# Upper-part weight rounding taken off the scalar engine for all split weights after q0 and k0

A Trainium2 kernel in raw Bass, reviewed for correctness before it was run.

## The reference

~~~python
import math
import jax, jax.numpy as jnp
from jax import lax
import numpy as np
D_MODEL = 1024
BATCH = 1
SEQ = 512
DEPTH = 1
CHUNK = 64
Q_BLOCK = 128
PLE_DIM = 256
D_MIX = D_MODEL
D_ATTN = D_MIX // 2
D_CONV = D_MIX - D_ATTN
N_HEADS_A = 4
HEAD_DIM_V = D_ATTN // N_HEADS_A
HEAD_DIM_QK = HEAD_DIM_V // 2
CONV_WIDTH = 3
N_IN_PARTS = 8
D_IN = 4 * D_ATTN + 4 * D_CONV
EPS = 1e-6
SUBLN_EPS = 1e-5
def rms_norm(x, gain, eps=EPS):
    xf = x.astype(jnp.float32)
    y = xf * lax.rsqrt(jnp.mean(xf * xf, axis=-1, keepdims=True) + eps)
    return (y * gain.astype(jnp.float32)).astype(x.dtype)
def alibi_slopes(n_heads):
    return jnp.exp2(-8.0 * jnp.arange(1, n_heads + 1, dtype=jnp.float32) / n_heads)
def diff_attention(q, k, v, lam, slopes):
    seq = q.shape[1]
    scale = HEAD_DIM_QK ** -0.5
    outs = []
    for q0 in range(0, seq, Q_BLOCK):
        k_end = q0 + Q_BLOCK
        t = jnp.arange(q0, k_end)
        s = jnp.arange(k_end)
        scores = jnp.einsum('bqhmd,bkhmd->bhmqk', q[:, q0:k_end], k[:, :k_end]).astype(jnp.float32) * scale
        dist = jnp.abs(t[:, None] - s[None, :]).astype(jnp.float32)
        allowed = (s[None, :] // CHUNK) <= (t[:, None] // CHUNK)
        bias = jnp.where(allowed[None], -slopes[:, None, None] * dist[None], -jnp.inf)
        probs = jax.nn.softmax(scores + bias[None, :, None], axis=-1)
        weights = probs[:, :, 0] - lam * probs[:, :, 1]
        outs.append(jnp.einsum('bhqk,bkhd->bqhd', weights.astype(v.dtype), v[:, :k_end]))
    return jnp.concatenate(outs, axis=1)
def first_inputs(seed: int = 0) -> dict:
    key = jax.random.key(seed)
    ks = jax.random.split(key, 16)
    f32 = jnp.float32
    x = jax.random.normal(ks[0], (BATCH, SEQ, D_MODEL), f32)
    p = jax.random.normal(ks[1], (DEPTH, BATCH, SEQ, PLE_DIM), f32)
    pre_norm_gain = 1.0 + 0.02 * jax.random.normal(ks[2], (DEPTH, D_MODEL), f32)
    w_in = jax.random.normal(ks[3], (DEPTH, D_MODEL, D_IN), f32) * D_MODEL ** -0.5
    lambda_q1 = 0.1 * jax.random.normal(ks[4], (DEPTH, HEAD_DIM_QK), f32)
    lambda_k1 = 0.1 * jax.random.normal(ks[5], (DEPTH, HEAD_DIM_QK), f32)
    lambda_q2 = 0.1 * jax.random.normal(ks[6], (DEPTH, HEAD_DIM_QK), f32)
    lambda_k2 = 0.1 * jax.random.normal(ks[7], (DEPTH, HEAD_DIM_QK), f32)
    subln_gain = 1.0 + 0.02 * jax.random.normal(ks[8], (DEPTH, HEAD_DIM_V), f32)
    conv_w = jax.random.normal(ks[9], (DEPTH, CONV_WIDTH, D_CONV), f32) * CONV_WIDTH ** -0.5
    w_out = jax.random.normal(ks[10], (DEPTH, D_MIX, D_MODEL), f32) * D_MIX ** -0.5
    post_norm_gain = 1.0 + 0.02 * jax.random.normal(ks[11], (DEPTH, D_MODEL), f32)
    w_ple_proj = jax.random.normal(ks[12], (DEPTH, PLE_DIM, D_MODEL), f32) * PLE_DIM ** -0.5
    ple_norm_gain = 1.0 + 0.02 * jax.random.normal(ks[13], (DEPTH, D_MODEL), f32)
    w_ple_gate = jax.random.normal(ks[14], (DEPTH, D_MODEL, D_MODEL), f32) * D_MODEL ** -0.5
    return {"x": x, "p": p, "pre_norm_gain": pre_norm_gain, "w_in": w_in,
            "lambda_q1": lambda_q1, "lambda_k1": lambda_k1, "lambda_q2": lambda_q2,
            "lambda_k2": lambda_k2, "subln_gain": subln_gain, "conv_w": conv_w,
            "w_out": w_out, "post_norm_gain": post_norm_gain, "w_ple_proj": w_ple_proj,
            "ple_norm_gain": ple_norm_gain, "w_ple_gate": w_ple_gate}
def first_block(x, p, pre_norm_gain, w_in, lambda_q1, lambda_k1, lambda_q2, lambda_k2,
              subln_gain, conv_w, w_out, post_norm_gain, w_ple_proj, ple_norm_gain, w_ple_gate):
    bsz, seq, _ = x.shape
    slopes = alibi_slopes(N_HEADS_A)
    for i in range(DEPTH):
        lambda_init = 0.8 - 0.6 * math.exp(-0.3 * i)
        h = rms_norm(x, pre_norm_gain[i])
        proj = h @ w_in[i]
        q, k, v, z_a, b_gate, c_gate, u, z_c = jnp.split(proj, N_IN_PARTS, axis=-1)
        q = q.reshape(bsz, seq, N_HEADS_A, 2, HEAD_DIM_QK)
        k = k.reshape(bsz, seq, N_HEADS_A, 2, HEAD_DIM_QK)
        v = v.reshape(bsz, seq, N_HEADS_A, HEAD_DIM_V)
        lam = (jnp.exp(jnp.sum((lambda_q1[i] * lambda_k1[i]).astype(jnp.float32)))
               - jnp.exp(jnp.sum((lambda_q2[i] * lambda_k2[i]).astype(jnp.float32)))
               + lambda_init)
        attn = diff_attention(q, k, v, lam, slopes)
        attn = rms_norm(attn, subln_gain[i], SUBLN_EPS) * (1.0 - lambda_init)
        attn = attn.reshape(bsz, seq, D_ATTN) * jax.nn.silu(z_a)
        g = c_gate * u
        g_pad = jnp.pad(g, ((0, 0), (CONV_WIDTH - 1, 0), (0, 0)))
        conv = conv_w[i, 0] * g_pad[:, 0:seq]
        for j in range(1, CONV_WIDTH):
            conv = conv + conv_w[i, j] * g_pad[:, j:j + seq]
        conv_out = b_gate * conv * jax.nn.silu(z_c)
        mixed = jnp.concatenate([attn, conv_out], axis=-1) @ w_out[i]
        x = x + rms_norm(mixed, post_norm_gain[i])
        e = rms_norm(p[i] @ w_ple_proj[i], ple_norm_gain[i])
        x = x + jax.nn.sigmoid(x @ w_ple_gate[i]) * e
    return x
N_META = 16
MLA_HEADS = 8
MLA_Q_RANK = 384
MLA_KV_RANK = 256
MLA_NOPE = 128
MLA_ROPE = 64
MLA_V = 128
ROPE_HALF = MLA_ROPE // 2
ROPE_THETA = 10000.0
GLA_HEADS = 4
GLA_DK = D_MODEL // 2
GLA_DV = D_MODEL
GLA_HK = GLA_DK // GLA_HEADS
GLA_HV = GLA_DV // GLA_HEADS
GLA_GATE_RANK = 16
GLA_TAU = 16.0
GLA_CHUNK = 16
PEER_HEADS = 8
PEER_NKEYS = 128
PEER_EXPERTS = PEER_NKEYS * PEER_NKEYS
PEER_QDIM = 256
PEER_HALF = PEER_QDIM // 2
PEER_TOPK = 16
PEER_BLOCK = 16
SPLITS = (MLA_Q_RANK, MLA_KV_RANK, MLA_ROPE, GLA_DK, GLA_DK, GLA_DV, GLA_GATE_RANK, GLA_DV, D_MODEL, D_MODEL)
D_IN_2 = MLA_Q_RANK + MLA_KV_RANK + MLA_ROPE + 2 * GLA_DK + GLA_DV + GLA_GATE_RANK + GLA_DV + 2 * D_MODEL
def rmsnorm(x, g):
    x32 = x.astype(jnp.float32)
    y = x32 * lax.rsqrt(jnp.mean(x32 * x32, axis=-1, keepdims=True) + EPS)
    return (y * g.astype(jnp.float32)).astype(x.dtype)
def rope_tables(n):
    inv_freq = ROPE_THETA ** (-jnp.arange(ROPE_HALF, dtype=jnp.float32) / ROPE_HALF)
    ang = jnp.arange(n, dtype=jnp.float32)[:, None] * inv_freq[None, :]
    return jnp.cos(ang), jnp.sin(ang)
def rope(x, cos, sin):
    x32 = x.astype(jnp.float32)
    x1, x2 = x32[..., :ROPE_HALF], x32[..., ROPE_HALF:]
    return jnp.concatenate([x1 * cos - x2 * sin, x2 * cos + x1 * sin], axis=-1).astype(x.dtype)
def mla_branch(c_q, c_kv, k_pe, q_norm, w_uq, kv_norm, w_ukv, qn_nope, qn_pe, kn_nope, kn_pe, cos, sin, cid):
    B, L, _ = c_q.shape
    q = (rmsnorm(c_q, q_norm) @ w_uq).reshape(B, L, MLA_HEADS, MLA_NOPE + MLA_ROPE)
    kv = (rmsnorm(c_kv, kv_norm) @ w_ukv).reshape(B, L, MLA_HEADS, MLA_NOPE + MLA_V)
    q_nope = rmsnorm(q[..., :MLA_NOPE], qn_nope)
    q_pe = rope(rmsnorm(q[..., MLA_NOPE:], qn_pe), cos[:, None, :], sin[:, None, :])
    k_nope = rmsnorm(kv[..., :MLA_NOPE], kn_nope)
    v = kv[..., MLA_NOPE:]
    k_pe = rope(rmsnorm(k_pe, kn_pe), cos, sin)
    scale = (MLA_NOPE + MLA_ROPE) ** -0.5
    lp = cid.shape[0]
    nb = lp // Q_BLOCK
    pad = ((0, 0), (0, lp - L), (0, 0), (0, 0))
    qn_b = jnp.pad(q_nope, pad).reshape(B, nb, Q_BLOCK, MLA_HEADS, MLA_NOPE).transpose(1, 0, 2, 3, 4)
    qp_b = jnp.pad(q_pe, pad).reshape(B, nb, Q_BLOCK, MLA_HEADS, MLA_ROPE).transpose(1, 0, 2, 3, 4)
    cq_b = cid.reshape(nb, Q_BLOCK)
    cid_k = cid[:L]
    def attend(blk):
        qn, qp, cq = blk
        s = (jnp.einsum('bqhd,bkhd->bhqk', qn, k_nope) + jnp.einsum('bqhd,bkd->bhqk', qp, k_pe)).astype(jnp.float32) * scale
        mask = cid_k[None, :] <= cq[:, None]
        s = jnp.where(mask, s, -jnp.inf)
        w = jax.nn.softmax(s, axis=-1).astype(v.dtype)
        return jnp.einsum('bhqk,bkhd->bqhd', w, v)
    out = lax.map(attend, (qn_b, qp_b, cq_b))
    out = out.transpose(1, 0, 2, 3, 4).reshape(B, lp, MLA_HEADS * MLA_V)
    return out[:, :L]
def gla_branch(gq, gk, gv, ga, gg, w_a2, b_a, g_norm):
    B, L, _ = gq.shape
    nc = L // GLA_CHUNK
    q = gq.reshape(B, L, GLA_HEADS, GLA_HK) * (GLA_HK ** -0.5)
    k = gk.reshape(B, L, GLA_HEADS, GLA_HK)
    v = gv.reshape(B, L, GLA_HEADS, GLA_HV)
    log_a = jax.nn.log_sigmoid((ga @ w_a2 + b_a).astype(jnp.float32)) / GLA_TAU
    log_a = log_a.reshape(B, L, GLA_HEADS, GLA_HK)
    def to_chunks(t):
        return t.reshape(B, nc, GLA_CHUNK, GLA_HEADS, t.shape[-1]).transpose(1, 0, 3, 2, 4).astype(jnp.float32)
    tri = jnp.tril(jnp.ones((GLA_CHUNK, GLA_CHUNK), dtype=bool))
    def step(S, inp):
        qc, kc, vc, lac = inp
        bcum = jnp.cumsum(lac, axis=2)
        o_inter = jnp.einsum('bhcd,bhde->bhce', qc * jnp.exp(bcum), S)
        diff = bcum[:, :, :, None, :] - bcum[:, :, None, :, :]
        decay = jnp.exp(jnp.where(tri[None, None, :, :, None], diff, -jnp.inf))
        A = jnp.einsum('bhid,bhjd,bhijd->bhij', qc, kc, decay)
        o_intra = jnp.einsum('bhij,bhje->bhie', A, vc)
        b_last = bcum[:, :, -1]
        k_dec = kc * jnp.exp(b_last[:, :, None, :] - bcum)
        S = jnp.exp(b_last)[..., None] * S + jnp.einsum('bhcd,bhce->bhde', k_dec, vc)
        return S, o_inter + o_intra
    S0 = jnp.zeros((B, GLA_HEADS, GLA_HK, GLA_HV), jnp.float32)
    _, o = lax.scan(step, S0, (to_chunks(q), to_chunks(k), to_chunks(v), to_chunks(log_a)))
    o = o.transpose(1, 0, 3, 2, 4).reshape(B, L, GLA_HEADS, GLA_HV).astype(gq.dtype)
    o = rmsnorm(o, g_norm).reshape(B, L, GLA_DV)
    return o * jax.nn.silu(gg)
def peer_ffn(h, w_q, sub_keys, u_tab, v_tab):
    B, L, D = h.shape
    q = (h @ w_q).reshape(B, L, PEER_HEADS, 2, PEER_HALF)
    s = jnp.einsum('blhpd,pnd->blhpn', q, sub_keys).astype(jnp.float32)
    top_s, top_i = lax.top_k(s, PEER_TOPK)
    cand_s = top_s[..., 0, :, None] + top_s[..., 1, None, :]
    cand_i = top_i[..., 0, :, None] * PEER_NKEYS + top_i[..., 1, None, :]
    best_s, best_pos = lax.top_k(cand_s.reshape(B, L, PEER_HEADS, PEER_TOPK * PEER_TOPK), PEER_TOPK)
    idx = jnp.take_along_axis(cand_i.reshape(B, L, PEER_HEADS, PEER_TOPK * PEER_TOPK), best_pos, axis=-1)
    gate = jax.nn.softmax(best_s, axis=-1)
    nb = L // PEER_BLOCK
    def blocks(t):
        return t.reshape((B, nb, PEER_BLOCK) + t.shape[2:]).swapaxes(0, 1)
    def expert_block(inp):
        hb, ib, gb = inp
        u = u_tab[ib]
        act = jax.nn.gelu(jnp.einsum('bpd,bphkd->bphk', hb, u).astype(jnp.float32), approximate=False)
        coef = (act * gb).astype(hb.dtype)
        return jnp.einsum('bphk,bphkd->bpd', coef, v_tab[ib])
    out = lax.map(expert_block, (blocks(h), blocks(idx), blocks(gate)))
    return out.swapaxes(0, 1).reshape(B, L, D)
def second_inputs(seed: int = 0) -> dict:
    key = jax.random.key(seed)
    ks = jax.random.split(key, 24)
    f32 = jnp.float32
    def nrm(k, shape, fan_in):
        return jax.random.normal(k, shape, f32) * (fan_in ** -0.5)
    def gain(k, shape):
        return 1.0 + 0.02 * jax.random.normal(k, shape, f32)
    return {
        "x": jax.random.normal(ks[0], (BATCH, SEQ, D_MODEL), f32),
        "meta": jax.random.normal(ks[1], (N_META, D_MODEL), f32),
        "norm_mix": gain(ks[2], (DEPTH, D_MODEL)),
        "w_in": nrm(ks[3], (DEPTH, D_MODEL, D_IN_2), D_MODEL),
        "mla_q_norm": gain(ks[4], (DEPTH, MLA_Q_RANK)),
        "mla_w_uq": nrm(ks[5], (DEPTH, MLA_Q_RANK, MLA_HEADS * (MLA_NOPE + MLA_ROPE)), MLA_Q_RANK),
        "mla_kv_norm": gain(ks[6], (DEPTH, MLA_KV_RANK)),
        "mla_w_ukv": nrm(ks[7], (DEPTH, MLA_KV_RANK, MLA_HEADS * (MLA_NOPE + MLA_V)), MLA_KV_RANK),
        "qn_nope": gain(ks[8], (DEPTH, MLA_NOPE)),
        "qn_pe": gain(ks[9], (DEPTH, MLA_ROPE)),
        "kn_nope": gain(ks[10], (DEPTH, MLA_NOPE)),
        "kn_pe": gain(ks[11], (DEPTH, MLA_ROPE)),
        "gla_w_a2": nrm(ks[12], (DEPTH, GLA_GATE_RANK, GLA_DK), GLA_GATE_RANK),
        "gla_b_a": 0.1 * jax.random.normal(ks[13], (DEPTH, GLA_DK), f32),
        "gla_norm": gain(ks[14], (DEPTH, GLA_HV)),
        "w_o_mla": nrm(ks[15], (DEPTH, MLA_HEADS * MLA_V, D_MODEL), MLA_HEADS * MLA_V),
        "w_o_gla": nrm(ks[16], (DEPTH, GLA_DV, D_MODEL), GLA_DV),
        "w_out": nrm(ks[17], (DEPTH, D_MODEL, D_MODEL), D_MODEL),
        "norm_ffn": gain(ks[18], (DEPTH, D_MODEL)),
        "peer_w_q": nrm(ks[19], (DEPTH, D_MODEL, PEER_HEADS * PEER_QDIM), D_MODEL),
        "peer_keys": nrm(ks[20], (DEPTH, 2, PEER_NKEYS, PEER_HALF), PEER_HALF),
        "peer_u": nrm(ks[21], (DEPTH, PEER_EXPERTS, D_MODEL), D_MODEL),
        "peer_v": nrm(ks[22], (DEPTH, PEER_EXPERTS, D_MODEL), PEER_HEADS),
    }
def second_block(x, meta, norm_mix, w_in, mla_q_norm, mla_w_uq, mla_kv_norm, mla_w_ukv, qn_nope, qn_pe, kn_nope, kn_pe, gla_w_a2, gla_b_a, gla_norm, w_o_mla, w_o_gla, w_out, norm_ffn, peer_w_q, peer_keys, peer_u, peer_v):
    B = x.shape[0]
    h = jnp.concatenate([jnp.broadcast_to(meta.astype(x.dtype)[None], (B, N_META, D_MODEL)), x], axis=1)
    L = h.shape[1]
    lp = -(-L // Q_BLOCK) * Q_BLOCK
    pos = jnp.arange(lp)
    cid = jnp.where(pos < N_META, 0, 1 + (pos - N_META) // CHUNK)
    cos, sin = rope_tables(L)
    offsets = [int(o) for o in np.cumsum(SPLITS)[:-1]]
    for l in range(DEPTH):
        n = rmsnorm(h, norm_mix[l])
        parts = jnp.split(n @ w_in[l], offsets, axis=-1)
        c_q, c_kv, k_pe, gq, gk, gv, ga, gg, gate_a, gate_b = parts
        y_a = mla_branch(c_q, c_kv, k_pe, mla_q_norm[l], mla_w_uq[l], mla_kv_norm[l], mla_w_ukv[l], qn_nope[l], qn_pe[l], kn_nope[l], kn_pe[l], cos, sin, cid)
        y_b = gla_branch(gq, gk, gv, ga, gg, gla_w_a2[l], gla_b_a[l], gla_norm[l])
        mix = jax.nn.sigmoid(gate_a) * (y_a @ w_o_mla[l]) + jax.nn.sigmoid(gate_b) * (y_b @ w_o_gla[l])
        h = h + mix @ w_out[l]
        h = h + peer_ffn(rmsnorm(h, norm_ffn[l]), peer_w_q[l], peer_keys[l], peer_u[l], peer_v[l])
    return h[:, N_META:]
def setup_inputs(seed=0):
    out = dict(first_inputs(seed))
    for name, value in second_inputs(seed + 1).items():
        if name != "x":
            out[name + "_2"] = value
    return out
def reference(
    x, p, pre_norm_gain, w_in, lambda_q1, lambda_k1, lambda_q2, lambda_k2, subln_gain, conv_w,
    w_out, post_norm_gain, w_ple_proj, ple_norm_gain, w_ple_gate, meta_2, norm_mix_2, w_in_2,
    mla_q_norm_2, mla_w_uq_2, mla_kv_norm_2, mla_w_ukv_2, qn_nope_2, qn_pe_2, kn_nope_2,
    kn_pe_2, gla_w_a2_2, gla_b_a_2, gla_norm_2, w_o_mla_2, w_o_gla_2, w_out_2, norm_ffn_2,
    peer_w_q_2, peer_keys_2, peer_u_2, peer_v_2,
):
    x = first_block(
        x, p, pre_norm_gain, w_in, lambda_q1, lambda_k1, lambda_q2, lambda_k2, subln_gain,
        conv_w, w_out, post_norm_gain, w_ple_proj, ple_norm_gain, w_ple_gate,
    )
    return second_block(
        x, meta_2, norm_mix_2, w_in_2, mla_q_norm_2, mla_w_uq_2, mla_kv_norm_2, mla_w_ukv_2,
        qn_nope_2, qn_pe_2, kn_nope_2, kn_pe_2, gla_w_a2_2, gla_b_a_2, gla_norm_2, w_o_mla_2,
        w_o_gla_2, w_out_2, norm_ffn_2, peer_w_q_2, peer_keys_2, peer_u_2, peer_v_2,
    )
_drawn_inputs = setup_inputs
def setup_inputs(seed=0):
    import zlib
    import numpy as np
    out = dict(_drawn_inputs(seed))
    spreads = {}
    factors = {'lambda_k1': 2.709,
     'lambda_q2': 2.903,
     'subln_gain': 3.712,
     'post_norm_gain': 2.822,
     'ple_norm_gain': 4.058,
     'norm_mix_2': 3.971,
     'mla_q_norm_2': 8.0,
     'mla_kv_norm_2': 8.0,
     'qn_nope_2': 8.0,
     'qn_pe_2': 8.0,
     'kn_nope_2': 8.0,
     'kn_pe_2': 8.0,
     'gla_b_a_2': 3.8,
     'gla_norm_2': 22.13,
     'norm_ffn_2': 25.768}
    for name, (base, spread) in spreads.items():
        noise = np.random.default_rng([zlib.crc32(name.encode()), seed]).standard_normal(out[name].shape)
        drawn = base * np.exp(spread * noise) if base else spread * noise
        out[name] = __import__('jax').numpy.asarray(drawn.astype(out[name].dtype))
    for name, factor in factors.items():
        out[name] = (out[name] * factor).astype(out[name].dtype)
    return out
~~~

## The kernel before

This version passed the check below.

Parts that the change does not touch are left out, as marked.

~~~python
from contextlib import ExitStack
import numpy as np
import concourse.bass as bass
from concourse import mybir
F32 = mybir.dt.float32
BF16 = mybir.dt.bfloat16
F32R = mybir.dt.float32r
U32 = mybir.dt.uint32
ALU = mybir.AluOpType
ACT = mybir.ActivationFunctionType
AX_X = mybir.AxisListType.X
P = 128
D = 1024
KD = D // P
T = 512
TT = T // P
META = 16
TM = T + META
CHUNK = 64
NEG = -1e30
HA = 4
DQK = 64
SCALE_A = DQK ** -0.5
SLOPES = [2.0 ** (-8.0 * (h + 1) / HA) for h in range(HA)]
LAMBDA_INIT = 0.8 - 0.6
HM = 8
ROPE = 64
SCALE_M = (128 + ROPE) ** -0.5
HG = 4
HK = 128
HV = 256
TAU = 16.0
LEVELS = [64, 32, 16, 8, 4, 2, 1]
HP = 8
NKEYS = 128
TOPK = 16
EG = 4
GROUPS = NKEYS // EG
HALF = 64
PIECES = T // HALF
BEFORE, BESIDE = 11, 17
QUADS = T // 4
TWO = 128
KEPT = (1 + (1 - 4 / TWO) ** 0.5) / 2
TWO_SUM = 1 / TWO + (1 - KEPT) ** 2
SCALE = 128
GAIN = (SCALE - 1) / SCALE
TILES = EG * GROUPS
USLOT = (1, 2, 3, 5, 0, 4)
STORES = 4
LEAD = 3
HALVES = 2 * GROUPS
VSLOTS, CSLOTS = 6, 4
# ... lines 54 to 61 left out
CA, CB = 4 * TOPK, 12 * 4
NCAND = CA + CB
EPS = 1e-6
SUBLN_EPS = 1e-5
CONST = {}
# ... lines 67 to 71 left out
NCONST = _at
VEC = {}
# ... lines 74 to 79 left out
NVEC = _at
SCALED = VEC["subln"][0]
FRONT = ("q0", "k0", "v0", "q1", "k1", "v1", "c0", "u0", "c1", "u1", "zc0", "zc1", "b0", "b1", "za0", "za1")
WEIGHTS = ([(name, 8, 256, True) for name in FRONT]
           + [(f"wo{m}", 8, 256, True) for m in range(4)] + [("ple", 2, 1024, False)]
           + [(f"pg{m}", 8, 256, True) for m in range(4)]
           + [("cq0", 8, 256, True), ("cq1", 8, 128, True), ("ckv0", 8, 128, True), ("ckv1", 8, 128, True),
              ("kpe0", 8, 128, True), ("uqn0", 3, 512, False), ("uqn1", 3, 512, False), ("uqp", 3, 512, False),
# ... lines 88 to 90 left out
           + [(f"{g}{m}", 8, 256, g == "ta") for m in range(4) for g in ("ta", "oa")]
           + [(f"gg{m}", 8, 256, True) for m in range(4)]
           + [(f"{g}{m}", 8, 256, True) for m in range(4) for g in ("tb", "ob")]
           + [(f"w2{m}", 8, 256, True) for m in range(4)] + [(f"pq{m}", 8, 256, True) for m in range(HP)])
WSLOT = 2048
PIECE = 512
NW = 4
NU = 2
WN = {w[0]: n for n, w in enumerate(WEIGHTS)}
WAT = {}
_at = 0
for _name, _k, _n, _ in WEIGHTS:
    WAT[_name] = _at
    _at += _k * _n
SPLIT = [w[0] for w in WEIGHTS if w[3]]
def low_pieces(name):
    _, k, n, _ = WEIGHTS[WN[name]]
    step = min(k, max(1, PIECE // n))
    starts = list(range(0, k, step))
    if name[0:2] == "wo":
        starts = starts[2:] + starts[:2]
    return [(a, a + step) for a in starts]
LOW_AT = {}
_at = 0
for _name in SPLIT:
    LOW_AT[_name] = _at
    _at += len(low_pieces(_name))
def low_count(name, k):
    pieces = low_pieces(name)
    return LOW_AT[name] + [a <= k < b for a, b in pieces].index(True) + 1
UP_ACT = ["q0", "k0"] + SPLIT[SPLIT.index("wo0"):SPLIT.index("pg3") + 1] + SPLIT[SPLIT.index("gg2"):]
UNITS_A = [(h, i) for h in range(HA) for i in range(TT)]
UNITS_M = [(h, i) for h in range(HM) for i in range(TT)]
SIDE_A = {u: (name[:-1], int(name[-1]))
          for u, name in zip((0, 1, 2, 3, 4, 5, 6, 7, 8, 9, 11, 13, 15), FRONT[3:])}
AHEAD_A = (0, 11, 13, 15)
PARTS = [f"qn{m}" for m in range(4)] + [f"qp{m}" for m in range(2)] + [f"kn{h}" for h in range(HM)]
PART_GROUPS = [PARTS[n:n + 2] for n in range(0, len(PARTS), 2)]
ROTATE_AT = 4
VALUES_AT = {4: 0, 5: 1, 6: 2}
LAST_VALUES = (3, 4)
SIDES = ([("gq", m, a) for m in (0, 1) for a in (0, 1)] + [("gk", h) for h in range(HG)]
         + [("gv", g, t) for g in range(3) for t in range(TT + 1)] + [("gv", 3, 0)])
SIDE_M = dict(zip([u for u in range(len(UNITS_M)) if UNITS_M[u][1]], SIDES))
assert len(SIDE_M) == len(SIDES)
HALF_M = TM // 2
MF = slice(T - HALF_M, T + HALF_M)
EARLY, LATE = slice(0, ROPE), slice(P - ROPE, P)
def psum_jobs():
    jobs = [("lam",), ("ss", "n1")]
    jobs += [("q", 0), ("k", 0), ("turn",), ("v", 0)]
    jobs += [("S", 0), ("S", 1)]
    for u, (h, i) in enumerate(UNITS_A):
        if h and i == 0:
            jobs.append(("O", h - 1))
        if u in AHEAD_A:
            jobs.append(SIDE_A[u])
        jobs.append(("T", u))
        if u + 2 < len(UNITS_A):
            jobs.append(("S", u + 2))
        if u == 10:
# ... lines 152 to 154 left out
    jobs.append(("O", HA - 1))
    jobs += [("wo", 0), ("ss", "sl1")]
    jobs += [("wo", m) for m in (1, 2, 3)] + [("ple", 0), ("ss", "post")] + [("ple", m) for m in (1, 2, 3)]
    jobs.append(("ss", "ple"))
    jobs += [("pg", m) for m in range(4)]
    jobs.append(("ss", "mix"))
    jobs += [("cq", 0), ("cq", 1), ("ckv", 0), ("ss", "cq"), ("ckv", 1), ("kpe", 0), ("ss", "ckv")]
# ... lines 162 to 188 left out
    for h in range(HG):
# ... lines 190 to 192 left out
        jobs += [("lev", h, 4), ("lev", h, 5), ("oa", h), ("lev", h, 6), ("lev", h, 7), ("kd", h), ("st", h), ("go", h)]
    jobs += [("ss", "g0"), ("ss", "g1"), ("gg", 0), ("ss", "g2"), ("ss", "g3")]
    jobs += [("gg", h) for h in range(1, HG)]
    for m in range(4):
        jobs += [("tb", m), ("ob", m)]
    jobs += [("w2", m) for m in range(4)]
    jobs.append(("ss", "ffn"))
    jobs += [("pq", 0)]
    for h in range(HP):
        if h + 1 < HP:
            jobs.append(("pq", h + 1))
        jobs.append(("ps", h))
    return {key: n for n, key in enumerate(jobs)}
JOB = psum_jobs()
NPAIR = 4
LAST_JOBS = list(JOB)[-NPAIR:]
# ... lines 209 to 215 left out
NORMS = ([("n1", D, True), ("sl0", 128, False), ("sl1", 128, False), ("post", D, True), ("ple", D, True),
# ... lines 217 to 220 left out
NORM = {n[0]: k for k, n in enumerate(NORMS)}
def squared_count(name):
    return sum(n[1] != D for n in NORMS[:NORM[name] + 1])
BIG = [n[0] for n in NORMS if n[1] == D]
ADDED = ["post", "mix", "ffn"]
def build(nc, A):
    ctx = ExitStack()
    with ctx:
        def sb(name, shape, dt=F32):
            return ctx.enter_context(nc.sbuf_tensor(name, shape, dt))
        def sem(name):
            return ctx.enter_context(nc.semaphore(name))
        def both(name, shape):
            with nc.sbuf_tensor(name, shape, F32) as wide:
                pass
            return wide, sb(name + "_parts", shape, F32R)
        wring, wparts = both("wring", [P, (NW + NU) * WSLOT])
        cst, cst_parts = both("cst", [P, NCONST])
        vec = sb("vec", [P, NVEC])
# ... lines 240 to 244 left out
        AREA = 25600
        area, area_parts = both("area", [P, AREA])
        ps = ctx.enter_context(nc.psum_tensor("ps", [P, 8, 512], F32))
# ... lines 248 to 275 left out
        FIRST_PARTS = (blocks(16392), blocks(12296))
        MIXIN_PARTS = (blocks(8192), blocks(12296))
# ... lines 278 to 280 left out
        O_PARTS = (blocks(16384), blocks(9280))
        MIX_PARTS = (blocks(20480), blocks(4160))
# ... lines 283 to 325 left out
        gate_s = sq_hi[:, 0:2048].rearrange("p (s a b) -> p s a b", s=2, a=2)
        pq = [view(24576, 2, T), view(0, 2, T)]
        sc = view(2048, HP, 2 * TT, P)
        at = 10240
        cand = view(at, TT, NCAND)
# ... lines 331 to 340 left out
        ent = view(at + 3712, TT, 3, P)
        bsum = view(at + 5248, TT, HP)
        entT = rt[:, :, :].rearrange("p a b -> p (a b)")[:, 0:3 * T].rearrange("p (a b) -> p a b", a=3)
        iota_ps = ps[:, 7, 0:P]
# ... lines 345 to 353 left out
        Q_PARTS = (h_first, h_rest)
# ... lines 355 to 469 left out
        def empties(ins, key):
            ins.then_inc(emptied[JOB[key] % NPAIR], 1)
        def slot(ring, index, name):
            _, k, n, _ = WEIGHTS[WN[name]]
            return ring[:, index * WSLOT:index * WSLOT + k * n].rearrange("p (k n) -> p k n", k=k)
        def W(name):
            return slot(wring, WN[name] % NW, name)
        def W_parts(name):
            return slot(wparts, NW + SPLIT.index(name) % NU, name), slot(wparts, WN[name] % NW, name)
        def unit_scores(u):
            n = META + (UNITS_M[u][1] + 1) * P
# ... lines 481 to 485 left out
        def norm_sq(name):
            if name in PARTS:
                return part_sq[PARTS.index(name) % 4]
            k = NORM[name]
            return sqbuf if NORMS[k][2] else small_sq[k % 2]
# ... lines 491 to 494 left out
        def _(sp):
# ... lines 496 to 501 left out
            for g, (name, k, n, _) in enumerate(WEIGHTS):
                if g == 0:
                    continue
                before = WEIGHTS[g - NW][0] if g >= NW else None
                if before == "pg3":
                    for m in range(4):
                        sp.wait_ge(x2_ready, m + 1)
# ... lines 509 to 522 left out
                if g == 2 * NW:
                    sp.dma_start(pin, A["pT"]).then_inc(p_in, 16)
                    sp.dma_start(keys_sb[:, :, :], A["keysT"]).then_inc(keys_in, 16)
                if before == "za1":
                    sp.dma_start(xs, A["xT"]).then_inc(x_in, 16)
                if before == "tb3":
                    sp.wait_ge(x2_stored, 64)
                    sp.dma_start(xs, A["x2"]).then_inc(x2_in, 16)
                if name == "pg3":
                    when_emptied(sp, ("S", len(UNITS_A) - 1))
                    sp.dma_start(wa2_sb, A["wa2"]).then_inc(keys_in, 16)
# ... lines 534 to 565 left out
            for n, tiles in enumerate(((0,), (1,), (2, 3), (4, 5))):
                when_filled(sp, ("pq", HP - 4 + n))
                for t in tiles:
                    load_u(t)
# ... lines 570 to 614 left out
        def _(pe):
# ... lines 616 to 720 left out
            def big_sums(name, width=T, pairs=range(4)):
# ... lines 722 to 725 left out
                for m in pairs:
                    if name in ADDED:
                        pe.wait_ge(pair_added, 4 * ADDED.index(name) + m + 1)
                    else:
                        pe.wait_ge(squares, 4 * BIG.index(name) + m + 1)
                    for k in (2 * m,) if name in ADDED else (2 * m, 2 * m + 1):
                        for at, n in ((0, T), (T, META)) if width == TM else ((0, T),):
# ... lines 733 to 741 left out
            def first_query(m):
# ... lines 743 to 745 left out
                pe.wait_ge(gained_low, m + 1)
                piece_arrived("q0", 2 * m)
                up, low = W_parts("q0")
                for k in (2 * m, 2 * m + 1):
                    for a in range(2):
# ... lines 751 to 755 left out
            def first_key():
                key = ("k", 0)
                claim(key)
                up, low = W_parts("k0")
                for a in range(2):
                    d = slice(a * P, (a + 1) * P)
                    for k in range(KD):
                        if a == 0:
                            piece_arrived("k0", k)
                        mm = two(pair(key)[:, a, :], (up[:, k, d], low[:, k, d]),
                                   (FIRST_PARTS[0][:, k, :], FIRST_PARTS[1][:, k, :]), k == 0, k == KD - 1)
# ... lines 767 to 841 left out
            def mix_out(m, a, ks):
                key = ("wo", m)
                if a == 0 and ks[0] == 4:
                    claim(key)
                up, low = W_parts(f"wo{m}")
                d = slice(a * P, (a + 1) * P)
                for k in ks:
                    if a == 0:
                        piece_arrived(f"wo{m}", k)
                    if m == 0 and a == 0 and k % 2 == 0:
                        pe.wait_ge(pair_split, {4: 1, 6: 2, 0: 3, 2: 4}[k])
# ... lines 853 to 877 left out
            for m in range(4):
                project_parts(("pg", m), X1_PARTS, 1)
            def latent_query(c, pairs):
                key = ("cq", c)
# ... lines 882 to 1113 left out
            from_states(HG - 1)
            project_h(("gg", 0))
            for h in (2, 3):
                sums(f"g{h}", ones, [[0, T]])
            for h in range(1, HG):
                project_h(("gg", h))
            for m in range(4):
                project_h(("tb", m))
                project_parts(("ob", m), O_PARTS, 2)
            def mix_product(m, a, ks):
                key = ("w2", m)
                if a == 0 and ks[0] == 0:
                    claim(key)
                up, low = W_parts(f"w2{m}")
                d = slice(a * P, (a + 1) * P)
                for k in ks:
                    if a == 0:
                        piece_arrived(f"w2{m}", k)
                        if m == 0 and k % 2 == 0:
                            pe.wait_ge(pair_split, 12 + k // 2 + 1)
# ... lines 1134 to 1144 left out
            def raw_query(h, pairs):
                key = ("pq", h)
                if pairs[0] == 0:
                    claim(key)
                up, low = W_parts(f"pq{h}")
                for m in pairs:
                    pe.wait_ge(gained_low, 8 + m + 1)
                    for k in (2 * m, 2 * m + 1):
                        piece_arrived(f"pq{h}", k)
                        for a in range(2):
                            d = slice(a * P, (a + 1) * P)
# ... lines 1156 to 1163 left out
            def query(h):
                if h == 1:
                    raw_query(1, range(4))
                else:
                    project_parts(("pq", h), Q_PARTS, 4, first=h == 2)
            for h in range(HP):
                if h + 1 < HP:
                    query(h + 1)
                key = ("ps", h)
                claim(key)
                when_emptied(pe, ("pq", h))
                for t in range(TT):
                    for a in range(2):
                        n = 2 * t + a
                        mm = pe.matmul(flat(key)[:, n * P:(n + 1) * P], pq[h % 2][:, a, t * P:(t + 1) * P],
                                       keys_sb[:, a, :], start=True, stop=True)
                fills(mm, key)
# ... lines 1181 to 1246 left out
        def _(act):
# ... lines 1248 to 1262 left out
                k = NORM[name]
                if k >= 2:
                    act.wait_ge(normed, k - 1)
                when_filled(act, ("ss", name))
                r = rt[:, k % 2, 0:width]
                src = flat(("ss", name))[:, MF if width == TM and name != "mix" else slice(0, width)]
                empties(act.activation(r, src, ACT.Ln, bias=V(eps), scale=1.0 / NORMS[k][1]), ("ss", name))
                when_emptied(act, ("ss", name))
                act.activation(r, r, ACT.Exp, scale=-0.5).then_inc(rooted, 1)
            def square_two(name, m, src, width=T, scale=1.0):
                k = NORM[name]
                if m == 0 and k:
                    when_filled(act, ("ss", NORMS[k - 1][0]))
                dst = sqbuf[:, 0:KD * width].rearrange("p (k t) -> p k t", k=KD)[:, 2 * m:2 * m + 2, :]
                act.activation(dst, src, ACT.Square, scale=scale).then_inc(squares, 1)
            def round_gained(turn, m, parts, src):
                act.wait_ge(gained, 4 * turn + m + 1)
                act.activation(parts[0][:, 2 * m:2 * m + 2, :], src[:, 2 * m:2 * m + 2, :], ACT.Copy,
                               scale=1.0 / SCALE).then_inc(gained_up, 1)
            def round_weights(name):
                i = SPLIT.index(name)
                g = WN[name]
                if i >= NU:
                    when_filled(act, last_job(SPLIT[i - NU]))
                act.wait_ge(w_in[g % NW], 16 * (g // NW + 1))
                pieces = low_pieces(name)
                for n in (0, 2):
                    k = slice(pieces[n][0], pieces[n + 1][1])
                    act.activation(W_parts(name)[0][:, k, :], W(name)[:, k, :], ACT.Copy, scale=GAIN
                                   ).then_inc(act_rounded, 1)
            def round_after(name):
                round_weights(SPLIT[SPLIT.index(name) + NU])
            for m in range(4):
                act.wait_ge(x_first[m], 16)
                square_two("n1", m, xs[:, 2 * m:2 * m + 2, :])
                act.wait_ge(w_first[m], 16)
                k = slice(2 * m, 2 * m + 2)
                act.activation(W_parts("q0")[0][:, k, :], W("q0")[:, k, :], ACT.Copy, scale=GAIN
                               ).then_inc(act_rounded, 1)
                if m:
                    round_gained(0, m - 1, FIRST_PARTS, mixin)
            round_gained(0, 3, FIRST_PARTS, mixin)
            round_weights("k0")
            act.wait_ge(first_consts, 32)
            copy_out(("lam",), small[:, 2:4], flat(("lam",))[:, 0:2], ACT.Exp)
            root("n1", T)
            def round_h(turn, name, width):
                for k in range(KD):
                    if k < KD - 1:
                        act.wait_ge(norm_part, (KD - 1) * turn + k + 1)
                    else:
                        act.wait_ge(normed, NORM[name] + 1)
                    act.activation(h_upper[:, k, 0:width], normed_x[:, k, 0:width], ACT.Copy, scale=1.0 / SCALE
                                   ).then_inc(h_rounded_k, 1)
            round_h(0, "n1", T)
            copy_out(("turn",), small[:, 312:316], flat(("turn",))[:, 0:TT])
            def copy_k(m):
                copy_out(("k", m), kT[:, 2 * m:2 * m + 2, :], pair(("k", m)))
            def copy_v(m):
                copy_out(("v", m), v_tok[:, :, 256 * m:256 * m + 256],
                         flat(("v", m)).rearrange("p (t n) -> p t n", t=TT))
            when_emptied(act, ("turn",))
# ... lines 1325 to 1348 left out
            exps_a(1)
            for u, (h, i) in enumerate(UNITS_A):
                if h and i == 0:
                    copy_a(h - 1)
                if u == 8:
                    when_emptied(act, ("O", 1))
                    square_heads(0)
                copy_out(("T", u), pT_sb[:, i, 0:i + 1, :], flat(("T", u))[:, 0:(i + 1) * P].rearrange(
                    "p (b t) -> p b t", b=i + 1))
                if u == 10:
                    root("sl0", 1024, "subeps")
                if u in SIDE_A:
                    g, m = SIDE_A[u]
                    if g == "q":
                        copy_out((g, m), qT[:, 2 * m:2 * m + 2, :], pair((g, m)))
                    if g == "k":
                        copy_k(m)
                    if g == "v":
                        copy_v(m)
                    if g == "c":
                        copy_out((g, m), cT[:, 2 * m:2 * m + 2, :], pair((g, m)))
                    if g == "zc":
                        copy_out((g, m), szT[:, 2 * m:2 * m + 2, :], pair((g, m)), ACT.Silu)
                    if g == "za":
                        copy_out((g, m), zaT[:, 2 * m:2 * m + 2, :], pair((g, m)), ACT.Silu)
                if u + 2 < len(UNITS_A):
                    exps_a(u + 2)
                if u == 12:
                    round_pair(0, MIXIN_PARTS, 4, mixin)
                    round_pair(1, MIXIN_PARTS, 6, mixin)
                if u == 13:
                    round_after("za0")
                if u == 14:
                    round_pair(2, MIXIN_PARTS, 0, mixin)
            copy_a(HA - 1)
            when_emptied(act, ("O", HA - 1))
            square_heads(1)
            round_after("za1")
            root("sl1", 1024, "subeps")
            round_pair(3, MIXIN_PARTS, 2, mixin)
            for m in range(4):
                round_after(f"wo{m}")
                square_two("post", m, pair(("wo", m)), scale=float(SCALE))
                copy_out(("wo", m), mixedT[:, 2 * m:2 * m + 2, :], pair(("wo", m)), scale=float(SCALE))
            root("post", T)
            for m in range(4):
                when_filled(act, ("ple", m))
                square_two("ple", m, pair(("ple", m)))
                copy_out(("ple", m), eT[:, 2 * m:2 * m + 2, :], pair(("ple", m)))
            for m in range(4):
                round_pair(4 + m, X1_PARTS, 2 * m, xs)
            root("ple", T)
            for m in range(4):
                if m < 2:
                    round_after(f"pg{m}")
                copy_out(("pg", m), sgT[:, 2 * m:2 * m + 2, :], pair(("pg", m)), ACT.Sigmoid, float(SCALE))
                act.wait_ge(x2_ready, m + 1)
                square_two("mix", m, resid[:, 2 * m:2 * m + 2, :], TM)
                round_gained(1, m, X2_PARTS, x2_gained)
            root("mix", TM)
            act.wait_ge(x2_stored, 64)
            round_h(1, "mix", TM)
            when_filled(act, ("ss", "mix"))
            when_emptied(act, ("cq", 0))
            act.activation(sqbuf[:, 0:2 * T].rearrange("p (a b) -> p a b", a=2), cq[:, 0:2, :], ACT.Square)
            when_emptied(act, ("cq", 1))
            square("cq", sqbuf[:, 2 * T:3 * T], cq[:, 2, :])
            def copy_tm(key, dst, rows=slice(0, P)):
                when_filled(act, key)
                act.activation(dst[rows, 0:META], flat(key)[rows, MF.start + T:MF.stop], ACT.Copy)
                empties(act.activation(dst[rows, META:TM], flat(key)[rows, MF.start:MF.start + T], ACT.Copy), key)
            copy_tm(("ckv", 0), ckv[:, 0, :])
            root("cq", T)
            copy_tm(("ckv", 1), ckv[:, 1, :])
            when_emptied(act, ("ckv", 1))
            square("ckv", norm_sq("ckv")[:, 0:2 * TM].rearrange("p (k t) -> p k t", k=2), ckv)
            when_filled(act, ("kpe", 0))
            act.activation(gaT[0:16, :], flat(("kpe", 0))[0:16, MF], ACT.Copy)
            copy_tm(("kpe", 0), kp, LATE)
            when_emptied(act, ("kpe", 0))
            square("kpe", norm_sq("kpe")[LATE, 0:TM], kp[LATE, :])
            root("ckv", TM)
            root("kpe", TM)
            def square_part(name):
                key = part_job(name)
                sq = norm_sq(name)
                n = PARTS.index(name)
                when_filled(act, ("ss", PARTS[n - 4] if n >= 4 else ("ckv", "kpe", "mix", "mix")[n]))
                when_filled(act, key)
# ... lines 1438 to 1442 left out
            def roots(names):
                for name in names:
                    n = PARTS.index(name)
                    key = ("ss", name)
                    width = TM if name[0:2] == "kn" else 1024
# ... lines 1448 to 1452 left out
                for name in names:
                    n = PARTS.index(name)
                    r = part_rt[n % 4][:, 0:TM if name[0:2] == "kn" else 1024]
                    when_emptied(act, ("ss", name))
# ... lines 1457 to 1542 left out
                if h + 1 < HG:
                    decay_terms(h + 1)
                act.wait_ge(kd_diff, h + 1)
                act.activation(kl[0], kl[0], ACT.Exp, scale=1 / TAU).then_inc(kd_exp, 1)
                key = ("kd", h)
                when_filled(act, key)
                if h:
                    when_filled(act, ("st", h - 1))
                act.activation(kdt[0:META, TT, :], flat(key)[0:META, 512:640], ACT.Copy)
                empties(act.activation(kdt[:, 0:TT, :].rearrange("p a b -> p (a b)"), flat(key)[:, 0:T], ACT.Copy), key)
            def square_head(h):
                when_emptied(act, ("go", h))
                square(f"g{h}", norm_sq(f"g{h}")[:, 0:1024].rearrange("p (a b) -> p a b", a=2),
                       oT[:, 2 * h:2 * h + 2, :])
            for h in range(HG - 1):
                square_head(h)
            copy_go(HG - 1)
            square_head(HG - 1)
            def silu(h):
                if h >= 2:
                    act.wait_ge(pair_made, 8 + h - 1)
                copy_out(("gg", h), gate_s[:, h % 2, :, :], pair(("gg", h)), ACT.Silu)
            def sigmoid(m):
                if m < 2:
                    act.wait_ge(pair_made, 8 + HG)
                else:
                    when_emptied(act, ("ob", m - 2))
                copy_out(("tb", m), gate_s[:, m % 2, :, :], pair(("tb", m)), ACT.Sigmoid)
            root("g0", T)
            root("g1", T)
            round_after("gg0")
            silu(0)
            root("g2", T)
            root("g3", T)
            for h in range(HG):
                if h + 1 < HG:
                    if h < 2:
                        round_after(f"gg{h + 1}")
                    silu(h + 1)
                    if h == 2:
                        round_after("gg3")
                round_pair(8 + h, O_PARTS, 2 * h, oT)
            round_after("tb0")
            sigmoid(0)
            for m in range(4):
                round_after(f"ob{m}")
                if m + 1 < 4:
                    round_after(f"tb{m + 1}")
                    sigmoid(m + 1)
                round_pair(12 + m, MIX_PARTS, 2 * m, mixT)
            for m in range(4):
                round_after(f"w2{m}")
                when_emptied(act, ("w2", m))
                square_two("ffn", m, xs[:, 2 * m:2 * m + 2, :])
                round_gained(2, m, X3_PARTS, x3_gained)
            round_after("pq0")
            root("ffn", T)
            for m in range(4):
                round_pair(16 + m, Q_PARTS, 2 * m, hs)
            round_after("pq1")
            def query(h):
                if h >= 2:
                    when_filled(act, ("ps", h - 2))
                if h >= 2:
                    copy_out(("pq", h), pq[h % 2], pair(("pq", h)))
                    if h + NU < HP:
                        round_after(f"pq{h}")
            def round_u(t):
                act.wait_ge(u_in[t % len(USLOT)], 16 * (t // len(USLOT) + 1))
                act.activation(u_two[t % len(USLOT)][0], u_raw[t % len(USLOT)], ACT.Copy, scale=GAIN
                               ).then_inc(u_rounded, 1)
            for h in range(HP):
                if h + 1 < HP:
                    query(h + 1)
                copy_out(("ps", h), sc[:, h].rearrange("p a b -> p (a b)"), flat(("ps", h)))
                if h == HP - 2:
                    round_u(0)
                    round_u(1)
            round_u(2)
            round_u(3)
            def beside(t):
                if t + 4 < TILES:
                    round_u(t + 4)
            def gelu(g, j):
                act.wait_ge(pre_done, EG * g + j + 1)
                if g >= 2:
                    act.wait_ge(hid_stored[g % 2], 16 * (g // 2))
                act.activation(hid_out[g % 2][:, j, :], ps[:, j, :], ACT.Gelu).then_inc(gelu_done, 1)
            def weigh_gates(n):
                q = n % 4
                act.wait_ge(hot_second, n + 1)
                if n >= 4:
                    act.wait_ge(spread, n - 3)
                for i in range(4):
                    t = 4 * n + i
                    ins = act.activation(gateB[:, q, i, 0, :], oneB[:, q, i, :], ACT.Copy, scale=entT[:, 2, t:t + 1])
                ins.then_inc(hot_gates, 1)
# ... lines 1640 to 1687 left out
        def _(dve):
# ... lines 1689 to 1729 left out
            def add_squares(name, m, width=T):
                sq = sqbuf[:, 0:KD * width].rearrange("p (k t) -> p k t", k=KD)
                dve.wait_ge(squares, 4 * BIG.index(name) + m + 1)
                dve.tensor_tensor(sq[:, 2 * m, :], sq[:, 2 * m, :], sq[:, 2 * m + 1, :], ALU.add).then_inc(pair_added, 1)
            def split_norm(turn, name, gain, width, between={}):
# ... lines 1735 to 1849 left out
            for m in range(4):
                when_emptied(dve, ("pg", m))
                sg = sgT[:, 2 * m:2 * m + 2, :]
                link(dve.tensor_tensor(sg, sg, eT[:, 2 * m:2 * m + 2, :], ALU.mult))
# ... lines 1854 to 1887 left out
            def part(name):
                kind, m = name[0:2], int(name[2:])
                key = part_job(name)
                r = part_rt[PARTS.index(name) % 4]
                if kind == "kn":
                    return kn[:, m, :], flat(key)[:, MF], r[:, 0:TM]
# ... lines 1894 to 2038 left out
            for h in range(HG):
                when_emptied(dve, ("gg", h))
                o = oT[:, 2 * h:2 * h + 2, :]
                dve.tensor_tensor(o, o, gate_s[:, h % 2, :, :], ALU.mult).then_inc(pair_made, 1)
# ... lines 2043 to 2045 left out
            for m in range(4):
                when_filled(dve, ("ob", m))
                when_emptied(dve, ("tb", m))
                if m:
                    dve.wait_ge(pair_made, 12 + m)
                empties(dve.tensor_tensor(mix_tmp, gate_s[:, m % 2, :, :], pair(("ob", m)), ALU.mult), ("ob", m))
                when_emptied(dve, ("ob", m))
                x = mixT[:, 2 * m:2 * m + 2, :]
                dve.scalar_tensor_tensor(x, x, 0.5, mix_tmp, ALU.mult, ALU.add).then_inc(pair_made, 1)
                split_pair(12 + m, MIX_PARTS, 2 * m, mixT)
            dve.wait_ge(x2_in, 16)
            for m in range(4):
                when_filled(dve, ("w2", m))
                x = resid[:, 2 * m:2 * m + 2, 0:T]
                empties(dve.scalar_tensor_tensor(x, pair(("w2", m)), float(SCALE), x, ALU.mult, ALU.add), ("w2", m))
                when_emptied(dve, ("w2", m))
                gain(m, xs, "ffn", x3_gained)
                add_squares("ffn", m)
                split_gained(2, m, X3_PARTS, x3_gained)
            r = inverse("ffn", T)
            def scale_query(h):
                key = ("pq", h)
                when_filled(dve, key)
                empties(dve.tensor_tensor(pq[h], pair(key), r.unsqueeze(1).to_broadcast([P, 2, T]), ALU.mult), key)
            for k in range(KD):
                ins = dve.scalar_tensor_tensor(hs[:, k, :], xs[:, k, :], V("ffn", k), r, ALU.mult, ALU.mult)
# ... lines 2072 to 2080 left out
            n_ent = TT * TOPK
            def best16(vals, index, src, n):
                for part in (slice(0, 8), slice(8, 16)):
                    for f in range(n):
                        ins = dve.max(vals[:, f, part], src[:, f, :])
                    link(ins)
                    for f in range(n):
                        ins = dve.max_index(index[:, f, part], vals[:, f, part], src[:, f, :])
                    link(ins)
                    if part.start == 0:
# ... lines 2091 to 2093 left out
            def sum_places(h):
# ... lines 2095 to 2099 left out
                link(ins)
            for h in range(HP):
                when_emptied(dve, ("ps", h))
                best16(topv, topi_u, sc[:, h], 2 * TT)
# ... lines 2104 to 2113 left out
                ins = dve.tensor_tensor(ent[:, :, 2, heads], best, best[:, :, 0:1].to_broadcast([P, TT, TOPK]),
                                        ALU.subtract)
                if h == HP - 1:
                    ins.then_inc(soft_diff, 1)
                pos = bpos_u.rearrange("p t k -> p (t k)")
# ... lines 2119 to 2129 left out
                for a in range(2):
                    dve.tensor_tensor(hot_places[a], turn_ij[:, a, :].unsqueeze(2).to_broadcast([P, n_ent, TOPK]),
                                      iota16.unsqueeze(1).to_broadcast([P, n_ent, TOPK]),
                                      ALU.is_equal).then_inc(places_hot, 1)
            sum_places(HP - 1)
            dve.wait_ge(soft_exp, 1)
            for t in range(TT):
                e3 = ent[:, t, 2, :].rearrange("p (h k) -> p h k", h=HP)
                ins = dve.tensor_reduce(bsum[:, t, :], e3, AX_X, ALU.add)
            link(ins)
            link(dve.reciprocal(bsum, bsum))
            for t in range(TT):
                e3 = ent[:, t, 2, :].rearrange("p (h k) -> p h k", h=HP)
                ins = dve.tensor_tensor(e3, e3, bsum[:, t, :].unsqueeze(2).to_broadcast([P, HP, TOPK]), ALU.mult)
            ins.then_inc(entries, 1)
            def one_hots(n):
# ... lines 2146 to 2208 left out
        def _(pool):
            pool.wait_ge(first_consts, 32)
            def split_group(i):
                name = SPLIT[i]
                g = WN[name]
                up, low = W_parts(name)
# ... lines 2215 to 2326 left out
def kernel(**inputs):
# ... lines 2328 to 2398 left out
    for name, a in arrays.items():
        ins[f"in_{name}_dram"] = np.ascontiguousarray(a)
        A[name] = nc.dram_tensor(f"in_{name}_dram", a.shape, F32, kind="ExternalInput").ap()
    A["gates"] = nc.dram_tensor("gate_table", (P, PIECES, GROUPS, EG * HALF), F32, kind="Internal").ap()
    A["hidden"] = nc.dram_tensor("hidden_table", (GROUPS, P, EG * T), F32, kind="Internal").ap()
    A["x2"] = nc.dram_tensor("x_after_first_block", (P, KD, T), F32, kind="Internal").ap()
    A["out"] = nc.dram_tensor("out_0_dram", (D, T), F32, kind="ExternalOutput").ap()
# ... lines 2406 to 2409 left out
~~~

## The change

Each split weight is divided into a rounded upper part in one of two part slots and a remainder left in its ring slot. Previously the scalar engine rounded the upper part for `q0`, `k0`, the `wo`/`pg` weights and everything from `gg2` on, while the pool engine did the rest. This version cuts `UP_ACT` down to `q0` and `k0` and removes every `round_after` call. The pool engine now produces both parts in one place, and the scalar engine is freed for activations and PSUM copies.

~~~diff
--- before.py
+++ after.py
@@ -117,9 +117,9 @@
     _at += len(low_pieces(_name))
 def low_count(name, k):
     pieces = low_pieces(name)
     return LOW_AT[name] + [a <= k < b for a, b in pieces].index(True) + 1
-UP_ACT = ["q0", "k0"] + SPLIT[SPLIT.index("wo0"):SPLIT.index("pg3") + 1] + SPLIT[SPLIT.index("gg2"):]
+UP_ACT = ["q0", "k0"]
 UNITS_A = [(h, i) for h in range(HA) for i in range(TT)]
 UNITS_M = [(h, i) for h in range(HM) for i in range(TT)]
 SIDE_A = {u: (name[:-1], int(name[-1]))
           for u, name in zip((0, 1, 2, 3, 4, 5, 6, 7, 8, 9, 11, 13, 15), FRONT[3:])}
@@ -1289,10 +1289,8 @@
                 for n in (0, 2):
                     k = slice(pieces[n][0], pieces[n + 1][1])
                     act.activation(W_parts(name)[0][:, k, :], W(name)[:, k, :], ACT.Copy, scale=GAIN
                                    ).then_inc(act_rounded, 1)
-            def round_after(name):
-                round_weights(SPLIT[SPLIT.index(name) + NU])
             for m in range(4):
                 act.wait_ge(x_first[m], 16)
                 square_two("n1", m, xs[:, 2 * m:2 * m + 2, :])
                 act.wait_ge(w_first[m], 16)
@@ -1375,20 +1373,16 @@
                     exps_a(u + 2)
                 if u == 12:
                     round_pair(0, MIXIN_PARTS, 4, mixin)
                     round_pair(1, MIXIN_PARTS, 6, mixin)
-                if u == 13:
-                    round_after("za0")
                 if u == 14:
                     round_pair(2, MIXIN_PARTS, 0, mixin)
             copy_a(HA - 1)
             when_emptied(act, ("O", HA - 1))
             square_heads(1)
-            round_after("za1")
             root("sl1", 1024, "subeps")
             round_pair(3, MIXIN_PARTS, 2, mixin)
             for m in range(4):
-                round_after(f"wo{m}")
                 square_two("post", m, pair(("wo", m)), scale=float(SCALE))
                 copy_out(("wo", m), mixedT[:, 2 * m:2 * m + 2, :], pair(("wo", m)), scale=float(SCALE))
             root("post", T)
             for m in range(4):
@@ -1398,10 +1392,8 @@
             for m in range(4):
                 round_pair(4 + m, X1_PARTS, 2 * m, xs)
             root("ple", T)
             for m in range(4):
-                if m < 2:
-                    round_after(f"pg{m}")
                 copy_out(("pg", m), sgT[:, 2 * m:2 * m + 2, :], pair(("pg", m)), ACT.Sigmoid, float(SCALE))
                 act.wait_ge(x2_ready, m + 1)
                 square_two("mix", m, resid[:, 2 * m:2 * m + 2, :], TM)
                 round_gained(1, m, X2_PARTS, x2_gained)
@@ -1569,45 +1561,32 @@
                     when_emptied(act, ("ob", m - 2))
                 copy_out(("tb", m), gate_s[:, m % 2, :, :], pair(("tb", m)), ACT.Sigmoid)
             root("g0", T)
             root("g1", T)
-            round_after("gg0")
             silu(0)
             root("g2", T)
             root("g3", T)
             for h in range(HG):
                 if h + 1 < HG:
-                    if h < 2:
-                        round_after(f"gg{h + 1}")
                     silu(h + 1)
-                    if h == 2:
-                        round_after("gg3")
                 round_pair(8 + h, O_PARTS, 2 * h, oT)
-            round_after("tb0")
             sigmoid(0)
             for m in range(4):
-                round_after(f"ob{m}")
                 if m + 1 < 4:
-                    round_after(f"tb{m + 1}")
                     sigmoid(m + 1)
                 round_pair(12 + m, MIX_PARTS, 2 * m, mixT)
             for m in range(4):
-                round_after(f"w2{m}")
                 when_emptied(act, ("w2", m))
                 square_two("ffn", m, xs[:, 2 * m:2 * m + 2, :])
                 round_gained(2, m, X3_PARTS, x3_gained)
-            round_after("pq0")
             root("ffn", T)
             for m in range(4):
                 round_pair(16 + m, Q_PARTS, 2 * m, hs)
-            round_after("pq1")
             def query(h):
                 if h >= 2:
                     when_filled(act, ("ps", h - 2))
                 if h >= 2:
                     copy_out(("pq", h), pq[h % 2], pair(("pq", h)))
-                    if h + NU < HP:
-                        round_after(f"pq{h}")
             def round_u(t):
                 act.wait_ge(u_in[t % len(USLOT)], 16 * (t // len(USLOT) + 1))
                 act.activation(u_two[t % len(USLOT)][0], u_raw[t % len(USLOT)], ACT.Copy, scale=GAIN
                                ).then_inc(u_rounded, 1)
~~~

## The check

The check is the build for the chip, then a run in the instruction-level simulator with its race detector on. The run must end, and the outputs must be finite and agree with the reference within bounds. The ways it can end:

A. it passes
B. a data race: two accesses to the same memory (SBUF, PSUM or DRAM) that nothing orders, a PSUM bank conflict among them
C. a semaphore race: a wait that different increments can meet, or an increment or clear that is not ordered with a wait and can change what the wait sees
D. deadlock or hang: instructions wait on each other for ever, whether the build finds the cycle, the simulator stops, or the run times out
E. NaN or inf turns up in an output or on the way
F. wrong values: finite, but they differ from the reference by more than the check allows
G. a read of memory that was never written or still holds another tile's data, or an access out of bounds
H. the build refuses the kernel: no space, an operand or instruction that the hardware rules do not allow, or a check of the builder such as low-precision accumulation
I. the chip stops the program with an error

## The review, before the run

**Coverage of the hand-over.** The removed calls map through `SPLIT[SPLIT.index(name) + NU]`.
- `za0` and `za1` gave `wo0` and `wo1`.
- `wo0` to `wo3` gave `wo2`, `wo3`, `pg0`, `pg1`, and `pg0`, `pg1` gave `pg2`, `pg3`.
- `gg0` onward gave `gg2` through `pq7`.

That is exactly the set dropped from `UP_ACT`, so no weight loses its rounding and none is rounded twice. `round_weights("k0")` remains.

**`act_rounded` counts.** `q0` still gives 4 increments and `k0` gives 2. Both keep their positions in `UP_ACT`, so earlier wait values should hold. The pool's own branch is not shown, but it already served `v0` to `za1` and `cq0` to `gg1`, which include the same 8x256 shape. The rotated `wo` pieces are (4,6), (6,8), (0,2), (2,4). They cover all eight blocks in any engine's loop.

**Part slots and deadlock.** The pool's remainder previously needed ACT's upper part, which itself waited for `last_job(SPLIT[i - NU])`. The pool therefore already depended on that PE job. Removing the hop through ACT adds no cycle that can be seen.

**Waits that left with the calls.** `round_weights` did more than round. It began with `when_filled(act, last_job(SPLIT[i - NU]))`, so `round_after(f"wo{m}")` made ACT wait until PE had filled `("wo", m)`. Each removed site must be checked for a following PSUM read that leaned on this.

- `pg`, `gg`, `tb`, `pq` (except `pq0`, where `root("ffn", T)` comes next with its own fill wait): the next PSUM read is `copy_out`. It must carry its own fill wait, since the `c`, `zc` and `za` calls have no other. Safe.
- `w2`: `when_emptied(act, ("w2", m))` remains, and the square reads `xs` in SBUF. Safe.
- `wo`: the loop is now `square_two("post", m, pair(("wo", m)), scale=float(SCALE))` followed by `copy_out(("wo", m), ...)`. The square is the first reader of that PSUM pair. `square_two` has no fill wait for its source. Its only wait is, for `m == 0`, `when_filled(act, ("ss", NORMS[k - 1][0]))`, which is `("ss", "sl1")`.

The `ple` loop beneath shows the contrast. It has no rounding call and carries an explicit `when_filled(act, ("ple", m))` before the same kind of square.

**Working the `wo` site out.** For `m = 0`, `("wo", 0)` precedes `("ss", "sl1")` in `psum_jobs`, but that is claim order. `mix_out` claims when `ks[0] == 4`, so blocks 4 to 7 run first. Blocks 0 to 3 need `pair_split` at 3 and 4. The fourth pair is produced around ACT's `round_pair(3, MIXIN_PARTS, 2, mixin)`, immediately before the loop. When ACT issues the square, PE still has accumulating matmuls to issue into both banks of that pair. Seeing `sl1` filled does not show that `wo0` is complete.

For `m = 1, 2, 3` there is no wait at all. After `copy_out(("wo", 0), ...)` ACT goes straight to squaring `pair(("wo", 1))`, while PE is claiming or writing that pair. The wait inside `copy_out(("wo", 1), ...)` comes one instruction too late.

The result is an ACT read of PSUM that nothing orders against PE writes in the same banks. The Trainium skill's PSUM page says such a same bank and quadrant overlap is a collision, even on different columns. These banks held earlier jobs, so never-written NaN is unlikely. On a chip, `post` could be normalised by wrong sums of squares, and the values could then be off.

**Numerics.** The scale `GAIN` and the upper/remainder split should be unchanged on pool, as for the weights it already handled.

**Least trust:** `square_two("post", m, pair(("wo", m)), ...)` without a preceding `when_filled(act, ("wo", m))`.

Chances: A 4%, B 84%, C 2%, D 2%, E 1%, F 4%, G 2%, H 1%, I 0%.

Forecast: B.

## The result

The version failed with a data race.

~~~text
PsumBankConflict: PSUM bank conflict (core 0): Activation READ(ps) and the earlier PE WRITE(ps) both use PSUM bank 0, partitions 0-31, and nothing orders them: the earlier instruction is PE instruction #701 and engine Activation is only synchronized with PE instructions through #689. Two engines may not access one 2048-byte PSUM bank within the same 32-partition quadrant at the same time, reads included and whether or not their bytes overlap (here partitions 0-127 on PE and 0-127 on Activation): the bank is one single-ported RAM per partition and the hardware does not arbitrate. On trn2 the NEFF runs to completion and NRT reports TRAINIUM_NC_ERROR_TYPE_PSUM_COLLISION (NRT_EXEC_COMPLETED_WITH_ERR, code 1004), a colliding read can return corrupted data and a colliding Activation or DVE write is mostly dropped; measured for every pairing of a PE write, an Activation read or write and a DVE read or write in one block, clean across quadrants and across banks. Order the two with a semaphore wait, or put them on different banks. (neuron-cc's scheduler fences such pairs, in a pass concourse does not run; Tile serializes the accesses to each PSUM bank.)
Prior Instruction I-1857 :  PE Matmult out=[dt.float32@ps_set:[[4096, 128], [1, 512]]] in=[dt.float32r@area_parts_set+12808:[[25600, 128], [1, 512]], dt.float32r@wring_parts_set+256:[[12288, 128], [1, 128]]] start_tensor_calc=False stop_tensor_calc=False tile_size=(128, 128) tile_position=(0, 0) 
Current Instruction I-11295 : ACT Activation wait:S[filled1]>=15 out=[dt.float32@sqbuf_set:[[4224, 128], [1, 1024]]] in=[dt.float32@ps_set:[[4096, 128], [1, 1024]], 0, 128, 0] func=ActivationFunctionType.Square  update:S[squares]++1
~~~

## The repair

A later version passed the same check. Against the failing version:

~~~diff
--- before.py
+++ after.py
@@ -1376,18 +1376,19 @@
                     round_pair(1, MIXIN_PARTS, 6, mixin)
                 if u == 14:
                     round_pair(2, MIXIN_PARTS, 0, mixin)
             copy_a(HA - 1)
             when_emptied(act, ("O", HA - 1))
             square_heads(1)
             root("sl1", 1024, "subeps")
             round_pair(3, MIXIN_PARTS, 2, mixin)
             for m in range(4):
+                when_filled(act, ("wo", m))
                 square_two("post", m, pair(("wo", m)), scale=float(SCALE))
                 copy_out(("wo", m), mixedT[:, 2 * m:2 * m + 2, :], pair(("wo", m)), scale=float(SCALE))
             root("post", T)
             for m in range(4):
                 when_filled(act, ("ple", m))
                 square_two("ple", m, pair(("ple", m)))
                 copy_out(("ple", m), eT[:, 2 * m:2 * m + 2, :], pair(("ple", m)))
             for m in range(4):
                 round_pair(4 + m, X1_PARTS, 2 * m, xs)
~~~

## Why

**What went missing.** Before the change, the `post` loop opened each trip with `round_after(f"wo{m}")`. That calls `round_weights(SPLIT[SPLIT.index(name) + NU])`, whose first step is `when_filled(act, last_job(SPLIT[i - NU]))`. With `NU = 2`, the call for `wo0` rounds `wo2`, so the wait is on `last_job("wo0")`. The body of `last_job` is left out. The natural reading is the job `("wo", 0)`, and this fits the earlier version passing. The wait protected the part slot, but it also ordered the next line, `square_two("post", m, pair(("wo", m)), scale=float(SCALE))`, after PE's matmuls into that PSUM pair. Deleting the call took both effects away from ACT.

`square_two` waits on nothing that concerns its source. For `m == 0` it waits on the previous norm's sums, here `("ss", "sl1")`. For other trips it has no wait. The fill wait that `copy_out` evidently carries comes one instruction too late.

**Reading the message.** The ACT instruction is a `Square` writing `sqbuf` from offset 0 and reading 1024 columns of `ps` from offset 0. It is therefore the trip `m = 0`, and `("wo", 0)` sits in banks 0 and 1.

Its wait is `filled1>=15`. Counting jobs gives 8 before the attention units, then 16 `T`, 14 `S`, 13 side projections, 4 `O` and one `("ss", "sl0")`, which makes 56. The side and `sl0` lines are partly left out. `("wo", 0)` is then job 56, in pair 0, and `("ss", "sl1")` is job 57, in pair 1. Job 57 is the fifteenth use of pair 1. So the only wait on the square is the `sl1` one.

The PE instruction is an accumulating matmul into bank 0, with start and stop both false. Its weight operand is at `wring_parts` offset 256. Ring slot 0 belongs to `wo0`, since `WN["wo0"] % NW` is 16 % 4 = 0, and 256 elements in is block 1 with `a = 0`. Its other operand, at 12808, is 512 past the 12296 of `MIXIN_PARTS`, again block 1.

`mix_out` claims the pair at `ks[0] == 4`, so blocks 4 to 7 come first and block 1 belongs to the second half. ACT had proof of PE only through #689, and this write is #701, twelve instructions later. Seeing `sl1` filled did not show `wo0` finished, although `("wo", 0)` comes earlier in `psum_jobs`.

**The repair.** The single line `when_filled(act, ("wo", m))` makes ACT wait, on every trip, for the fill of the pair it is about to square. This cures the fault, because the square now reads finished sums. It does not merely quiet the check. If `copy_out` carries the same wait, that one becomes redundant.

The shorter `UP_ACT` and the other removed `round_after` calls stay in the passing version. Moving the rounding was therefore not the fault; one wait that left with it was.

**Not settled.** The message names only `m = 0`. By the code shown, trips 1 to 3 lacked a wait as well, but no run isolates them. Which PE instruction #689 is, and what numbers the unordered read would have given, are not shown.

## On a chip

Yes, it can do harm: the skill's PSUM page says an overlapping TensorE write and ScalarE read in one bank and quadrant raises `PSUM_COLLISION` (status 1004) and can return wrong data. Even without an overlap in time, the code lets ACT square partial sums, which would spoil the `post` normalisation. No chip run is shown.

## The review in hindsight

The forecast and the cause were both right. The deciding step was to treat `round_after` as more than rounding: "`round_weights` did more than round." The review then went through the `pg`, `gg`, `tb`, `pq`, `w2` and `wo` sites and asked which next PSUM read had leaned on the lost `when_filled`; it did not list the `za` and `ob` sites. The `ple` loop, with its explicit `when_filled(act, ("ple", m))`, confirmed the missing line.

It also did not accept the `("ss", "sl1")` wait as cover. It noted that job order is claim order and that blocks 0 to 3 of `wo0` come in the second half of the accumulation. The message bears this out with a matmul on block 1.

## What to carry to other kernels

When a call is removed or moved to another engine, list the semaphore waits inside it and check what the following instructions of the old engine relied on them for. For each PSUM read after a removed call, find the wait, direct or through another engine's waits, that shows that same PSUM job filled and stands before the read. A wait on a different job is no proof by itself, even if that job was numbered later, because a group may claim its banks early and finish accumulating late.
